# A change to a kernel

A Trainium2 kernel in Tile. Each change is traced through the code before it is run; then its result is given, and at the end why.

## The inputs

From the reference program:

~~~python
D_MODEL = 1024
BATCH = 1
SEQ = 256
DEPTH = 2
CHUNK = 64
N_A_LAYERS = max(1, DEPTH // 2)
N_B_LAYERS = DEPTH - N_A_LAYERS
GLA_HEADS = 4
GLA_DK = D_MODEL // 2 // GLA_HEADS
GLA_DV = D_MODEL // GLA_HEADS
GLA_GATE_RANK = 16
GLA_GATE_TAU = 16.0
GLA_HK = GLA_HEADS * GLA_DK
GLA_HV = GLA_HEADS * GLA_DV
GLA_IN = 2 * GLA_HK + 2 * GLA_HV + GLA_GATE_RANK
DIFF_HEADS = 8
DIFF_DH = D_MODEL // (2 * DIFF_HEADS)
DIFF_DV = 2 * DIFF_DH
DIFF_QK = DIFF_HEADS * DIFF_DH
Q_BLOCK = 128
REL_BUCKETS = 32
REL_MAX_DIST = 128
MOE_GROUPS = 4
MOE_EXPERTS_PER_GROUP = 4
MOE_EXPERTS = MOE_GROUPS * MOE_EXPERTS_PER_GROUP
MOE_TOPK = 2
MOE_FF = D_MODEL // 2
DEEPNORM_ALPHA = (2.0 * DEPTH) ** 0.25
DEEPNORM_BETA = (8.0 * DEPTH) ** -0.25
LN_EPS = 1e-5
NEG_INF = -1e30
D_CONV = 256
CONV_GROUPS = 4
CONV_WIDTH = 3
D_GMLP = 256
GMLP_HEADS = 4
GMLP_HEAD_DIM = D_GMLP // GMLP_HEADS
GMLP_CHUNK = 128
HEAD_DIM = 64
NSA_HEADS = 8
NSA_KV_HEADS = 2
NSA_GROUP = NSA_HEADS // NSA_KV_HEADS
def setup_inputs(seed=0):
    out = dict(first_inputs(seed))
    for name, value in second_inputs(seed + 1).items():
        if name != "x":
            out[name + "_2"] = value
    return out
def setup_inputs(seed=0):
    import zlib
    import numpy as np
    out = dict(_drawn_inputs(seed))
    spreads = {}
    factors = {'b_lam_k1': 8.0, 'b_lam_q2': 8.0, 'b_g_sub': 3.939, 'ck_b1_2': 2.935}
    for name, (base, spread) in spreads.items():
        noise = np.random.default_rng([zlib.crc32(name.encode()), seed]).standard_normal(out[name].shape)
        drawn = base * np.exp(spread * noise) if base else spread * noise
        out[name] = jnp.asarray(drawn.astype(out[name].dtype))
    for name, factor in factors.items():
        out[name] = (out[name] * factor).astype(out[name].dtype)
    return out
~~~

## The kernel

This version passes the check below. Parts that the changes do not touch are left out, as marked.

~~~python
import math
from contextlib import ExitStack
import concourse.bass as bass
import concourse.tile as tile
from concourse import mybir
from concourse.masks import make_identity
from concourse._compat import with_exitstack
F32 = mybir.dt.float32
F32R = mybir.dt.float32r
BF16 = mybir.dt.bfloat16
I32 = mybir.dt.int32
AF = mybir.ActivationFunctionType
# ... lines 13 to 16 left out
P = 128
T = 256
D = 1024
NK = D // P
# ... lines 21 to 37 left out
def block_kernel(ctx: ExitStack, tc: tile.TileContext, A: dict, out: bass.AP, stop=None, cap=CAP):
    nc = tc.nc
    V, S, G, PE = nc.vector, nc.scalar, nc.gpsimd, nc.tensor
    def pool(stack, **kw):
        return stack.enter_context(tc.tile_pool(**kw))
    def phase_pool(stack, name, bufs=1):
        return pool(stack, name=name, bufs=bufs, reuse_waits="tile")
    const = pool(ctx, name="const", bufs=1)
    stream = pool(ctx, name="stream", bufs=1)
    base = pool(ctx, name="base", bufs=1)
    tiny = pool(ctx, name="tiny", bufs=2)
    psum = pool(ctx, name="psum", bufs=2, space=PSUM)
    dram = pool(ctx, name="dram", bufs=1, space=DRAM)
    uid = [0]
    def nm(s):
        uid[0] += 1
        return f"{s}_{uid[0]}"
    def ps(tag):
        return psum.tile([P, 512], F32, tag=tag, name=nm(tag), bufs=4 if tag == "acc" else 2)
    next_unit = [0]
    behind = []
    def unit(sub=V):
# ... lines 60 to 63 left out
        else:
            r = stream.tile([P, UNIT], F32, tag="raw", name=f"raw{u}", bufs=RAW)
            nc.sync.dma_start(r, A["wts"][u])
        hi = stream.tile([P, UNIT], F32R, tag="hi", name=f"hi{u}", bufs=HL)
        lo = stream.tile([P, UNIT], F32R, tag="lo", name=f"lo{u}", bufs=HL)
        for c in range(2):
            s = slice(c * UNIT // 2, (c + 1) * UNIT // 2)
            for ins in split(hi[:, s], lo[:, s], r[:, s], sub):
                queue_behind(ins)
        return hi, lo
    def queue_behind(ins):
        for b in behind:
            if b.ins.engine == ins.ins.engine:
                tc.add_manual_dep(ins.ins, b.ins.name,
                                  mybir.DependencyInfo(mybir.DependencyClass.NoSync, mybir.DependencyReason.DATA),
                                  reason="issue order")
    def mm3(o, lh, ll, rh, rl, start, stop):
        PE.matmul(o, lh, rh, start=start, stop=False)
        PE.matmul(o, lh, rl, start=False, stop=False)
        return PE.matmul(o, ll, rh, start=False, stop=stop)
    def split(hi, lo, src, sub=V):
        return [S.copy(hi, src), sub.tensor_tensor(lo, src, hi, op=ALU.subtract)]
    def row_bcast(eng, dst, src, offset, n):
        eng.dma_start(dst, bass.AP(tensor=src.tensor, offset=src.offset + offset, ap=[[0, dst.shape[0]], [1, n]]))
    x32 = base.tile([P, NK, T], F32, tag="x32", name="x32_0")
    first = stream.tile([P, UNIT], F32, tag="raw", name="raw0", bufs=RAW)
    for q in range(2):
        nc.sync.dma_start(x32[:, q * 4:q * 4 + 4, :], A["xT"][:, q * 4:q * 4 + 4, :])
        nc.sync.dma_start(first[:, q * 1024:q * 1024 + 1024], A["wts"][0][:, q * 1024:q * 1024 + 1024])
    ident = const.tile([P, P], F32, name="ident")
    make_identity(nc, ident)
    io = const.tile([P, P], F32, name="io")
    G.iota(io, pattern=[[1, P]], base=1, channel_multiplier=0, allow_small_or_imprecise_dtypes=True)
# ... lines 97 to 104 left out
    V.tensor_scalar(upper, jp, 0.0, None, op0=ALU.is_gt)
# ... lines 106 to 108 left out
    V.tensor_scalar(lower64, jp, 0.0, None, op0=ALU.is_lt)
# ... lines 110 to 115 left out
    V.tensor_scalar(mask_ge, jp, 0.0, None, op0=ALU.is_ge)
# ... lines 117 to 124 left out
    V.tensor_scalar(cmp_neg, cmp_end, 0.0, NEG, op0=ALU.is_gt, op1=ALU.mult)
    cmp_01 = const.tile([P, 2, 15], F32, name="cmp_01")
    V.tensor_scalar(cmp_01, cmp_end, 0.0, None, op0=ALU.is_le)
    halves_of = const.tile([P, 2, 31], F32, name="halves_of")
    for i in range(2):
        V.tensor_tensor(halves_of[:, i, :], ident[:, i * 64:i * 64 + 31], ident[:, i * 64 + 32:i * 64 + 63], op=ALU.add)
    base_e = const.tile([P, 4], F32, name="base_e")
    G.memset(base_e, math.e)
    def load_router(layer):
        rw = const.tile([P, NK, 20], F32, tag="route_w", name=nm("route_w"))
        rb = const.tile([P, 20], F32, tag="route_b", name=nm("route_b"))
        tc.keep_in_program_order(S.dma_start(rw, A["route_w"][layer]))
        row_bcast(S, rb, A["route_b"], layer * 20, 20)
        return rw, rb
    def rsqrt(dst, var, n):
        t = tiny.tile([P, 4], F32, tag="rs", name=nm("rs"), bufs=4)
        V.tensor_scalar(t[:, :n], var, EPS, None, op0=ALU.add)
        G.tensor_tensor(dst, t[:, :n], mhalf[:, :n], op=ALU.pow)
    def neg_scores(out, neg_max, p, bias):
        V.tensor_tensor_reduce(out, p, bias, scale=-1.0, scalar=3e38, op0=ALU.add, op1=ALU.min, accum_out=neg_max)
    ax = base.tile([P, 2, D], F32, name="ax")
    def new_pair():
        return (base.tile([P, NK, T], F32R, tag="xh", name=nm("xh")),
                base.tile([P, NK, T], F32R, tag="xl", name=nm("xl")))
    ln_idx = [0]
    def load_gb():
        i = ln_idx[0]
        ln_idx[0] += 1
        gb = base.tile([P, 2, D], F32, tag="gb", name=nm("gb"))
# ... lines 154 to 160 stand in the diff
            if tb:
                with tc.issue_after(self.last.ins):
                    return self._high(tb)
            return self._high(tb)
        def _high(self, tb):
            with tc.high_priority(200):
                return self._rows(tb)
        def _rows(self, tb):
            r, accs = ax[:, tb, :], self.accs[tb]
            halves = [slice(h * 512, (h + 1) * 512) for h in range(2)]
            sums = tiny.tile([P, 2], F32, tag="lns", name=nm("lns"))
            sq = tiny.tile([P, 1], F32, tag="lnq", name=nm("lnq"))
            mean = tiny.tile([P, 1], F32, tag="lnm", name=nm("lnm"))
# ... lines 174 to 182 stand in the diff
            with first:
                for h, sl in enumerate(halves):
                    V.scalar_tensor_tensor(accs[h], r[:, sl], mean, self.gb[:, 0, sl], op0=ALU.add, op1=ALU.mult)
            V.tensor_scalar(var, sq, 1.0 / D, EPS, op0=ALU.mult, op1=ALU.add)
            self.alone = [square, G.tensor_tensor(rs, var, mhalf[:, :1], op=ALU.pow)]
            with second:
                for h, sl in enumerate(halves):
                    self.last = V.scalar_tensor_tensor(r[:, sl], accs[h], rs, self.gb[:, 1, sl],
                                                       op0=ALU.mult, op1=ALU.add)
            return r
        def transposed(self, tb, r, put):
            for q in range(2):
                pt = ps("acc")
                for i in range(4):
                    k = q * 4 + i
                    PE.transpose(pt[:, i * P:(i + 1) * P], r[:, k * P:(k + 1) * P], ident)
                last = put((slice(None), slice(q * 4, q * 4 + 4), slice(tb * P, tb * P + P)),
                    pt.rearrange("p (a b) -> p a b", a=4))
            return last
    def ln_to_T(ln):
        pair = new_pair()
        def step(tb, second=None):
            r = ln.rows(tb)
            if second:
                behind[:] = ln.alone[1:]
                second()
            with tc.high_priority(200):
                behind[:] = ln.transposed(tb, r, lambda sl, p: split(pair[0][sl], pair[1][sl], p))
# ... lines 211 to 217 left out
    def mm_B(o, x, u, cb):
        wh, wl = u
        for k in range(NK):
            s = slice(k * 256 + cb * P, k * 256 + cb * P + P)
            mm3(o[:, :T], wh[:, s], wl[:, s], x[0][:, k, :], x[1][:, k, :], k == 0, k == NK - 1)
    def mm_A(o, x, u, tb, half=None, late=False):
        wh, wl = u
        ts_ = slice(tb * P, tb * P + P)
        n = 256 if half is None else 512
        blocks = [(kk, kk + (4 * half if half else 0)) for kk in range(UNIT // n)]
# ... lines 228 to 230 left out
        for i, ((kk, k), (part, w)) in enumerate(terms):
            last = PE.matmul(o[:, :n], x[part][:, k, ts_], w[:, kk * n:kk * n + n],
                             start=i == 0 and blocks[0][1] == 0,
                             stop=i == len(terms) - 1 and blocks[-1][1] == NK - 1)
        return last
    def out_proj(y, us, tb, accs, first=0, start=True, stop=True):
        ts_ = slice(tb * P, tb * P + P)
        for n, (wh, wl) in enumerate(us):
            order = [(kb, h, p) for kb in range(2) for h in range(2) for p in ((0, wh), (0, wl), (1, wh))]
            if n == 0:
                order.sort(key=lambda o: o[2][0])
            if n == len(us) - 1:
                order.sort(key=lambda o: o[1])
            for i, (kb, h, (part, w)) in enumerate(order):
                k = first + n * 2 + kb
                s = slice(kb * 1024 + h * 512, kb * 1024 + h * 512 + 512)
                PE.matmul(accs[h], y[part][:, k, ts_], w[:, s],
                          start=start and n == 0 and not any(o[1] == h for o in order[:i]),
                          stop=stop and n == len(us) - 1 and not any(o[1] == h for o in order[i + 1:]))
    def rows_to_T(r, y, tb, k0, nk, tags):
        for q in range(0, nk, 4):
            n = min(4, nk - q)
            pt = ps(tags[(q // 4) % len(tags)])
            for i in range(n):
                PE.transpose(pt[:, i * P:(i + 1) * P], r[:, (q + i) * P:(q + i + 1) * P], ident)
            sl = (slice(None), slice(k0 + q, k0 + q + n), slice(tb * P, tb * P + P))
            last = split(y[0][sl], y[1][sl], pt[:, :n * P].rearrange("p (a b) -> p a b", a=n))
        return last
    def gla():
        with ExitStack() as st:
# ... lines 261 to 263 left out
            for q in range(4):
                sl = (slice(None), slice(q * 2, q * 2 + 2), slice(None))
                split(x[0][sl], x[1][sl], x32[sl])
            wlr = c.tile([P, NK, 16], F32, name="wlr")
            S.dma_start(wlr, A["gla_lr"])
            wg2 = c.tile([33, 512], F32, name="wg2")
            V.memset(wg2, 0.0)
            S.dma_start(wg2[0:16, :], A["a_w_gate2"][0])
            S.dma_start(wg2[32:33, :], A["a_b_gate"])
# ... lines 273 to 275 left out
            pk = [ps("acc"), ps("acc")]
            for half in range(2):
                for tb in range(2):
                    mm_A(pk[tb], x, us[half], tb, half)
            pl = ps("ma")
            for k in range(NK):
                PE.matmul(pl[:16, :T], wlr[:, k, :], x32[:, k, :], start=k == 0, stop=k == NK - 1)
            S.copy(lrT[0:16, :], pl[:16, :T])
            v = [c.tile([P, D], F32, tag=f"v{tb}", name=f"v{tb}") for tb in range(2)]
            def values(h):
                us = [unit(), unit()]
                po = [ps("ma"), ps("mb")]
                for half in range(2):
                    for tb in range(2):
                        mm_A(po[tb], x, us[half], tb, half)
# ... lines 291 to 294 left out
            y = c.tile([P, 2, D], F32, name="y")
            zs = y[:, 0, :].rearrange("p (a b) -> p a b", a=2)
            t = y[:, 1, :].rearrange("p (a b) -> p a b", a=2)
            for tb in range(2):
                z = ps("acc")
# ... lines 300 to 303 left out
            S.activation(t, t, AF.Exp, scale=-1.0)
# ... lines 305 to 307 left out
            for tb in range(2):
                after = ps("acc")
                PE.matmul(after, lower64, la[:, tb, :], start=True, stop=True)
                S.activation(kd[:, tb, :], after, AF.Exp, scale=1.0 / 16.0)
                V.tensor_tensor(kd[:, tb, :], pk[tb], kd[:, tb, :], op=ALU.mult)
            dec = c.tile([P, 4, 4], F32, name="dec")
            pd = ps("acc")
# ... lines 315 to 318 left out
            S.activation(dec.rearrange("p a b -> p (a b)"), pd[:, :16], AF.Exp, scale=1.0 / 16.0)
# ... lines 320 to 322 left out
            for i in range(2):
                u = unit()
                for cb in range(2):
                    o = ps(("ma", "mb")[cb])
# ... lines 327 to 329 left out
            tc.keep_in_program_order(S.dma_start(ax, A["x"].rearrange("o (t p) d -> p (o t) d", p=P)))
# ... lines 331 to 334 left out
            gb = load_gb()
            sg = c.tile([P, 2, D], F32, name="sg")
# ... lines 337 to 339 left out
            def norm(tb):
                ss = tiny.tile([P, 4], F32, tag="ss", name=nm("ss"))
                rs = tiny.tile([P, 4], F32, tag="rs4", name=nm("rs4"))
                for h in range(4):
                    sl = slice((h % 2) * 256, (h % 2) * 256 + 256)
                    S.activation(y[:, tb, h * 256:(h + 1) * 256], po[tb][h // 2][:, sl], AF.Square, scale=1.0 / 16.0,
                                 accum_out=ss[:, h:h + 1])
                rsqrt(rs, ss, 4)
                V.tensor_tensor(sg[:, tb, :], sg[:, tb, :], gn, op=ALU.mult)
                for h in range(4):
                    sl = slice((h % 2) * 256, (h % 2) * 256 + 256)
# ... lines 351 to 354 left out
            def new_keys(tb):
                for hp in range(2):
                    pkv = [ps(("ma", "mb")[hp]) for _ in range(2)]
                    added[tb, hp] = pkv
                    for i in range(2):
                        h = hp * 2 + i
                        for half in range(2):
                            pt = slice(half * 64, half * 64 + 64)
                            last = PE.matmul(pkv[half][:, i * 256:(i + 1) * 256], kd[pt, tb, h * P:(h + 1) * P],
                                             v[tb][pt, h * 256:(h + 1) * 256], start=True, stop=True)
                return last
            def gate(ch, hf):
                tb, half = divmod(ch, 2)
                if hf == 0:
                    gates[ch] = ps("acc")
                last = mm_A(gates[ch], x, ur[half * 2 + hf], tb, hf)
                if hf == 1:
                    S.activation(sg[:, tb, half * 512:(half + 1) * 512], gates[ch], AF.Silu)
                return last
            def read(ch):
                tb, half = divmod(ch, 2)
                pt = slice(half * 64, half * 64 + 64)
                if half == 0:
                    po[tb] = [ps("acc"), ps("acc")]
                cur = w.tile([P, 4, 256], F32, tag="state", name=nm("state"))
                for hp in range(2):
                    pkv = added[tb, hp][half]
                    if ch == 0:
                        V.tensor_copy(cur[:, hp * 2:hp * 2 + 2, :].rearrange("p a b -> p (a b)"), pkv)
                    else:
                        for i in range(2):
                            h = hp * 2 + i
                            V.scalar_tensor_tensor(cur[:, h, :], state[0][:, h, :], dec[:, h, ch:ch + 1],
                                                   pkv[:, i * 256:(i + 1) * 256], op0=ALU.mult, op1=ALU.add)
                for h in range(4):
                    last = PE.matmul(po[tb][h // 2][pt, (h % 2) * 256:(h % 2) * 256 + 256],
                                     qT[:, h, ch * 64:(ch + 1) * 64], cur[:, h, :], start=True, stop=True)
                state[0] = cur
                return last
            gates, yTs = {}, []
            def turn(tb):
                yT = [c.tile([P, NK, P], F32R, tag=t, name=nm("yT")) for t in (f"v{tb}", ("la", "kd")[tb])]
                yTs.append(yT)
                behind[:] = rows_to_T(y[:, tb, :], yT, 0, 0, NK, ("ma", "mb"))
# ... lines 399 to 402 left out
            last = None
            for piece, *args in pieces:
                with (tc.issue_after(last.ins) if last else ExitStack()):
                    ins = piece(*args)
                last = ins or last
            us += [unit(), unit()]
            accs = []
            for tb in range(2):
                if tb:
                    turn(1)
                accs.append([ps("acc"), ps("acc")])
                out_proj(yTs[tb], us, 0, accs[tb])
            return LN(gb, accs), scratch, router
    def moe(layer, ln, wr, rb):
        XX = new_pair()
        xT = base.tile([P, NK, T], F32, tag="x32", name=nm("x32"))
        Xr = [[t[:, tb * 4:(tb + 1) * 4, :].rearrange("p a b -> p (a b)") for tb in range(2)] for t in XX]
        with ExitStack() as st:
            c = phase_pool(st, f"moe{layer}")
            w = phase_pool(st, f"moew{layer}", 2)
            sel_iota = io
            if cap != P:
                sel_iota = c.tile([P, P], F32, name="sel_iota")
                V.tensor_copy(sel_iota, io)
                V.memset(sel_iota[:, cap:], -1.0)
            oh = c.tile([P, 2, 4], F32, name="oh")
            posp = c.tile([P, 2, 4], F32, name="posp")
# ... lines 430 to 432 left out
            cnti = c.tile([P, 1], I32, name="cnti")
            def first_max(eq, val, mx):
                m = tiny.tile([P, 1], F32, tag="fm", name=nm("fm"))
                V.tensor_scalar(eq, val, mx, None, op0=ALU.is_equal)
                V.tensor_tensor(eq, eq, rev, op=ALU.mult)
                V.reduce_max(m, eq, axis=AX)
                return V.tensor_scalar(eq, eq, m, None, op0=ALU.is_equal)
            routed, chosen = {}, []
            def logits(tb):
                pl = ps("ma")
                for k in range(NK):
                    PE.matmul(pl[:, :20], xT[:, k, tb * P:(tb + 1) * P], wr[:, k, :], start=k == 0, stop=k == NK - 1)
                return pl
            def route(tb, pl):
                lg = c.tile([P, 20], F32, name=nm("lg"))
                V.tensor_tensor(lg, pl[:, :20], rb, op=ALU.add)
# ... lines 449 to 451 left out
                pp = ps("ma")
                for t in range(tb + 1):
                    PE.matmul(pp[:, 0:4], upper if t == tb else ones, oh[:, t, :], start=t == 0, stop=t == tb)
                V.scalar_tensor_tensor(posp[:, tb, :], pp[:, 0:4], 1.0, oh[:, tb, :], op0=ALU.add, op1=ALU.mult)
                routed[tb] = (lg, gmax)
            def slots(tb, g):
                return V.tensor_scalar(Pm[:, tb, g, :], sel_iota, posp[:, tb, g:g + 1], None, op0=ALU.is_equal)
            def weigh(tb):
# ... lines 460 to 481 left out
                V.scalar_tensor_tensor(pr2, oh1, -2.0, pr, op0=ALU.mult, op1=ALU.add)
                V.reduce_max(m2, pr2, axis=AX)
                first_max(oh2, pr2, m2)
                V.tensor_tensor(oh1, oh1, oh2, op=ALU.add)
                V.tensor_tensor(m1, m1, m2, op=ALU.add)
# ... lines 487 to 492 left out
            def group_weights(Pg, g, tag, bank="acc"):
                p = ps(bank)
                for tb in range(2):
                    PE.matmul(p[:, 0:4], Pg(tb).bitcast(F32), comb[:, tb, g, :], start=tb == 0, stop=tb == 1)
                cs = w.tile([P, 4], F32, tag="cs" + tag, name=nm("cs"))
                V.tensor_copy(cs, p[:, 0:4])
                return cs
            def group_PT(Pg, tag, bank="acc"):
                p = ps(bank)
                for tb in range(2):
                    PE.transpose(p[:, tb * P:(tb + 1) * P], Pg(tb).bitcast(F32), ident)
                PT = w.tile([P, T], F32R, tag="PT" + tag, name=nm("PT"))
                S.copy(PT, p[:, :T])
                return PT
            def gather(Pg, rows, banks=("acc", "acc")):
                p = [ps(banks[h]) for h in range(2)]
                for h in range(2):
                    sl = slice(h * 512, (h + 1) * 512)
                    for tb in range(2):
                        for i in range(2):
                            PE.matmul(p[h], Pg(tb), Xr[i][tb][:, sl], start=tb + i == 0, stop=tb + i == 2)
                    (S.copy if h == 0 else V.tensor_copy)(rows[:, sl], p[h])
            def gathered_T(rows, put, banks=("acc", "acc")):
                for h in range(2):
                    pt = ps(banks[h])
                    for j in range(4):
# ... lines 519 to 542 stand in the diff
                        sl = slice(h * 512, (h + 1) * 512)
                        V.tensor_tensor(ax[:, tb, sl], ax[:, tb, sl], res[tb][h], op=ALU.add)
            def hidden_T(h):
                p = ps("acc")
                for i in range(4):
                    PE.transpose(p[:, i * P:(i + 1) * P], h[:, i * P:(i + 1) * P], ident)
                return hidden_parts(p)
            def hidden_parts(p):
                hh = w.tile([P, 4, P], F32R, tag="hh", name=nm("hh"))
                hl = w.tile([P, 4, P], F32R, tag="hl", name=nm("hl"))
# ... lines 553 to 562 stand in the diff
                        order.sort(key=lambda o: o[1])
                    for fb, half in order:
                        f = n * 2 + fb
                        s = slice(fb * 1024 + half * 512, fb * 1024 + half * 512 + 512)
                        mm3(ycur[0][half], hh[:, f, :], hl[:, f, :], dh[:, s], dl[:, s],
                            e % 4 == 0 and f == 0, e % 4 == 3 and f == 3)
                if e % 4 == 3 and PT is not None:
                    add(scatter(PT, *y_parts(ycur[0], *y_tile())))
            middle = []
            def GU(xg, tag, us=None):
                o = ps(tag)
                for half in range(2):
                    wh, wl = us[half] if us else unit()
                    terms = [(kk, p) for kk in range(4) for p in ((0, wh), (0, wl), (1, wh))]
                    if us:
                        terms.sort(key=lambda t: t[1][0])
                    for i, (kk, (part, weights)) in enumerate(terms):
                        last = PE.matmul(o, xg[part][:, half * 4 + kk, :], weights[:, kk * 512:kk * 512 + 512],
                                  start=half == 0 and i == 0, stop=half == 1 and i == len(terms) - 1)
                    middle[half:] = [last]
                return o
            def prepare(g):
                Pg = lambda tb: Pm[:, tb, g, :]
                if g:
                    for tb in range(2):
                        slots(tb, g)
                rows = base.tile([P, D], F32, tag="x32", name=nm("xrow"))
                gather(Pg, rows)
                return rows, Pg
            gathered = []
            def prepared(rows, Pg):
                res = [w.tile([P, NK, P], F32R, tag=f"xg{i}", name=nm("xg")) for i in range(2)]
                def put(ks, p):
                    gathered[:] = split(res[0][:, ks, :], res[1][:, ks, :], p)
                gathered_T(rows, put)
                return res, Pg
            u0 = [unit(G)]
            lgs = []
            def parts(tb, sub, *ahead):
                behind[:] = ahead
                for ins in split(Xr[0][tb], Xr[1][tb], ax[:, tb, :], sub):
                    queue_behind(ins)
            for tb in range(2):
                with tc.high_priority(200):
                    r = ln.rows(tb)
                    if tb:
                        parts(0, G, *ln.alone)
                    act = ln.transposed(tb, r, lambda sl, p: S.copy(xT[sl], p))
                    if tb:
                        with tc.issue_after(ln.last.ins):
                            route(0, lgs[0])
                            slots(0, 0)
                        behind[:] = chosen
                        u0.append(unit())
                    lgs.append(logits(tb))
            parts(1, G, act)
            with tc.high_priority(200):
                route(1, lgs[1])
                slot = slots(1, 0)
            behind[:] = [act, slot]
# ... lines 623 to 628 stand in the diff
                if e % 4 == 0:
                    xg, Pg = nxt
                pg_ = GU(xg, "ma", None if e else u0)
                with tc.issue_after(middle[0].ins):
                    if e == 0:
                        for tb in range(2):
                            weigh(tb)
                            queue_behind(S.mul(ax[:, tb, :], ax[:, tb, :], ALPHA))
                        pc = ps("acc")
                        for tb in range(2):
                            PE.matmul(pc[:, 0:4], ones, oh[:, tb, :], start=tb == 0, stop=tb == 1)
                        V.reduce_max(cnt, pc[:, 0:4], axis=AX)
                        V.tensor_copy(cnti, cnt)
                    if e % 4 == 0:
                        cs = group_weights(Pg, g, "")
                        PT = group_PT(Pg, "")
                if pend:
                    hT = hidden_T(pend[1])
                sgt = w.tile([P, 512], F32, tag="sg", name=nm("sg"))
                S.activation(sgt, pg_, AF.Silu)
                if e % 4 == 3 and g < 3:
                    nxt = prepare(g + 1)
                pu_ = GU(xg, "mb")
                h = w.tile([P, 512], F32, tag="h", name=nm("h"))
# ... lines 653 to 710 stand in the diff
        c = base.tile([32, 2048], F32, tag="gb", name="relb")
        tab, oneh, rows = c[:, 0:8], c[:, 512:896], c[0:8, 1024:1408]
        tc.keep_in_program_order(S.dma_start(tab, A["rel_table"]))
        S.dma_start(oneh, A["buckets"])
        p = ps("acc")
        PE.matmul(p[0:8, :384], tab, oneh, start=True, stop=True)
        S.copy(rows, p[0:8, :384])
        S.dma_start(once, rows)
        S.dma_start(scratch, bass.AP(tensor=once.tensor, offset=once.offset, ap=[[0, P], [384, 8], [1, 384]]))
        return scratch
    def diff(scratch, ln):
        x, ln_step = ln_to_T(ln)
        with ExitStack() as st:
            c = phase_pool(st, "diff")
            w = phase_pool(st, "diffw", 2)
            Tb = c.tile([P, 8, 256], F32, name="Tb")
            ks = [c.tile([P, 2, 2, T], F32, tag=f"ks{hq}", name=f"ks{hq}") for hq in range(2)]
            qz = {}
            wTs = c.tile([P, 8, 3, P], F32, name="wTs")
            v = c.tile([P, 2, D], F32, name="v")
            def proj_v(h, lead=None):
                us = [unit()]
                if not lead:
                    us.append(unit(G))
                for tb in range(2):
                    if lead:
                        lead(tb, None if tb else lambda: us.append(unit(G)))
                    o = ps("acc")
                    for half in range(2):
                        mm_A(o, x, us[half], tb, half, lead is not None and half == 0)
                    last = S.copy(v[:, tb, h * 512:(h + 1) * 512], o)
                return tc.issue_after(last.ins)
# ... lines 743 to 745 left out
            with after:
                S.dma_start(Tb, bass.AP(tensor=scratch.tensor, offset=scratch.offset + 127,
                                        ap=[[8 * 384 - 1, P], [384, 8], [1, 256]]))
                for i, n in enumerate(("b_lam_q1", "b_lam_k1", "b_lam_q2", "b_lam_k2")):
                    row_bcast(S, lm[:, i, :], A[n], 0, 64)
                row_bcast(S, gsub, A["b_g_sub"], 0, P)
            V.memset(Tb[0:64, :, 192:256], NEG)
            lsum = c.tile([P, 2], F32, name="lsum")
            for i in range(2):
                lsc = w.tile([P, 64], F32, tag="lsc", name=nm("lsc"))
                V.scalar_tensor_tensor(lsc, lm[:, 2 * i, :], 1.0, lm[:, 2 * i + 1, :], op0=ALU.mult, op1=ALU.mult,
                                       accum_out=lsum[:, i:i + 1])
# ... lines 758 to 760 left out
            V.tensor_scalar(lam, lam, LAMBDA_INIT, None, op0=ALU.add)
            V.tensor_scalar(gsub, gsub, 1.0 - LAMBDA_INIT, None, op0=ALU.mult)
            def proj_qk(i, j, cb, u):
                o = ps("acc")
                mm_B(o, x, u, cb)
                if i % 2 == 0:
# ... lines 767 to 770 left out
                    for par in range(2):
                        rows = slice(par * 64, par * 64 + 64)
                        S.mul(qz[j, i // 2][rows, par, cb, :], o[rows, :T], 0.125)
                else:
                    copy = V.tensor_copy if (i, j) == (3, 1) else S.copy
                    copy(ks[j][:, i // 2, cb, :], o[:, :T])
# ... lines 777 to 781 left out
            def fill_v(tb):
                if tb == 0:
                    held["v"] = [unit(), unit()]
                o = ps("acc")
                for half in range(2):
                    mm_A(o, x, held["v"][half], tb, half)
                S.copy(v[:, tb, 512:1024], o)
            xs = base.tile([P, 2 * D], F32, tag="x32", name=nm("xs"))
            waiting = [xs[:, 1024:1280], xs[:, 1280:1536], xs[:, 0:512], xs[:, 512:1024]]
            sums = [c.tile([P, 2], F32, name=f"sum{n}") for n in range(4)]
            prs = {}
            def scores(hq, t, i):
                qb, first = t // 2, hq * 4 + t % 2
                nk = P * (qb + 1)
                if i == 0:
                    pr, sm = waiting[t].rearrange("p (a b) -> p a b", a=2), sums[t]
# ... lines 798 to 801 left out
                p = ps("ma")
                for o in range(2):
                    PE.matmul(p[:, o * nk:(o + 1) * nk], qz[hq, i][:, t % 2, o, qb * P:(qb + 1) * P],
                              ks[hq][:, i, o, :nk], start=True, stop=True)
                for o in range(2):
                    neg_scores(pr[:, o, :], mx[:, o:o + 1], p[:, o * nk:(o + 1) * nk], Tb[:, first + 2 * o, 256 - nk:])
                for o in range(2):
                    S.activation(pr[:, o, :], pr[:, o, :], AF.Exp, scale=-1.0, bias=mx[:, o:o + 1],
                                 accum_out=sm[:, o:o + 1])
                V.reciprocal(sm, sm)
                if i == 1:
                    V.tensor_scalar(sm, sm, lam, None, op0=ALU.mult)
                    for o in range(2):
                        act = S.activation(pr[:, o, :], pr[:, o, :], AF.Copy, scale=sm[:, o:o + 1])
                        last = V.scalar_tensor_tensor(pr[:, o, :], waiting[t].rearrange("p (a b) -> p a b", a=2)[:, o, :],
                                               sums[t][:, o:o + 1], pr[:, o, :], op0=ALU.mult, op1=ALU.subtract)
                    prs[hq, t] = pr
                    return [act, last]
            def weights_T(hq, t, bank="mb"):
# ... lines 821 to 824 left out
                for i in range(n):
                    last = PE.transpose(pt[:, i * P:(i + 1) * P],
                                        pr[:, i // (qb + 1), (i % (qb + 1)) * P:(i % (qb + 1) + 1) * P], ident)
                S.copy(wTs[:, first:first + 3:2, qb:qb + qb + 1, :],
                       pt[:, :n * P].rearrange("p (a b c) -> p a b c", a=2, b=qb + 1))
                return tc.issue_after(last.ins)
            gb = load_gb()
            router = load_router(1)
            yh = [Tb[:, 0:4, :].rearrange("p (a b) c -> p a (b c)", a=2), xs.rearrange("p (a b) -> p a b", a=4)[:, 0:2, :]]
            yTs = []
            def values(hq, bank):
                p = [ps(bank), ps(bank)]
                for qb in range(2):
                    for i in range(4):
                        h = hq * 4 + i
                        for kb in range(qb + 1):
                            last = PE.matmul(p[qb][:, i * P:(i + 1) * P], wTs[:, h, qb + kb, :],
# ... lines 842 to 844 left out
                    for i in range(4):
                        S.activation(yh[hq][:, qb, i * P:(i + 1) * P], p[qb][:, i * P:(i + 1) * P], AF.Square,
                                     scale=128.0 ** -0.5, accum_out=ss[:, i:i + 1])
                    rsqrt(rs, ss, 4)
                    for i in range(4):
                        V.scalar_tensor_tensor(yh[hq][:, qb, i * P:(i + 1) * P], p[qb][:, i * P:(i + 1) * P],
                                               rs[:, i:i + 1], gsub, op0=ALU.mult, op1=ALU.mult)
                return tc.issue_after(last.ins)
            def values_T(hq):
                yTs.append([c.tile([P, 4, T], F32R, tag=f"ks{hq}", name=f"yh{hq}"),
                            c.tile([P, 4, T], F32R, tag="qz", name=f"yl{hq}", bufs=2)])
                for qb in range(2):
                    last = rows_to_T(yh[hq][:, qb, :], yTs[hq], qb, 0, 4, ("mb",))
# ... lines 858 to 885 left out
            accs = [[ps("acc"), ps("acc")] for _ in range(2)]
# ... lines 887 to 907 left out
    def ffn(ln):
        x, ln_step = ln_to_T(ln)
        with ExitStack() as st:
# ... lines 911 to 913 left out
                return (w.tile([P, T], F32R, tag="hh", name=nm("hh"), bufs=4),
                        w.tile([P, T], F32R, tag="hl", name=nm("hl"), bufs=4))
            def down(f, hT, dw, tb):
                fb = f % 2
                for h in range(2):
                    s = slice(fb * 1024 + h * 512, fb * 1024 + h * 512 + 512)
                    mm3(accs[tb][h], hT[0][:, tb * P:(tb + 1) * P], hT[1][:, tb * P:(tb + 1) * P],
                        dw[0][:, s], dw[1][:, s], f == 0, f == nf - 1)
# ... lines 922 to 931 left out
            def rows_gu(ug, uu, tb, late=False):
                pg, pu = ps("ma"), ps("mb")
                mm_A(pg, x, ug, tb, None, late)
                mm_A(pu, x, uu, tb)
                with tc.high_priority(400):
                    sg = w.tile([P, 256], F32, tag="sg", name=nm("sg"))
# ... lines 938 to 941 left out
            def rows_T(h, hTs, tb, tag):
# ... lines 943 to 946 left out
                for fb in range(2):
                    last = split(hTs[fb][0][:, ts_], hTs[fb][1][:, ts_], pt[:, fb * P:(fb + 1) * P])
# ... lines 949 to 954 left out
            gb = load_gb()
            accs = [[ps("acc") for _ in range(2)] for _ in range(2)]
# ... lines 957 to 961 left out
            for pair in range(1, FF_PAIRS - 1):
                ug, uu = unit(), unit()
                dw = None
                for fb in range(2):
                    f = pair * 2 + fb
                    pg, pu = ps("ma"), ps("mb")
                    mm_B(pg, x, ug, fb)
                    mm_B(pu, x, uu, fb)
                    sg = w.tile([P, T], F32, tag="sg", name=nm("sg"))
# ... lines 971 to 973 left out
                    hT = h_pair(f)
# ... lines 975 to 994 left out
    def mixer(l, ln):
        x, ln_step = ln_to_T(ln)
        with ExitStack() as st:
# ... lines 998 to 1022 left out
                o = ps("ma")
                mm_A(o, x, us[0], tb, None, True)
                S.copy(vv[:, tb, :], o[:, :256])
                pgs.append(ps("mb"))
# ... lines 1027 to 1033 left out
            for i in range(2):
                o = ps(("ma", "mb")[i])
                mm_B(o, x, uc, i)
                for par in range(2):
                    rows = slice(par * 64, par * 64 + 64)
                    for g in range(2):
                        a = o[g * 64:(g + 1) * 64, par:T]
                        src = bass.AP(tensor=a.tensor, offset=a.offset, ap=[a.ap[0], [16, 2], [2, 8], [16, 15]])
# ... lines 1042 to 1055 left out
                o = ps("acc")
# ... lines 1057 to 1060 left out
                p = ps("ma")
# ... lines 1062 to 1072 left out
                p = ps("mb")
# ... lines 1074 to 1084 left out
                o = ps("acc")
# ... lines 1086 to 1092 left out
            p = ps("acc")
# ... lines 1094 to 1100 left out
            p = ps("acc")
# ... lines 1102 to 1111 left out
                o = ps("acc")
# ... lines 1113 to 1137 left out
            p = ps("ma")
# ... lines 1139 to 1144 left out
            p = ps("mb")
# ... lines 1146 to 1156 left out
                o = ps("acc")
# ... lines 1158 to 1162 left out
                    p = ps("acc")
# ... lines 1164 to 1181 left out
                pc = ps("ma")
# ... lines 1183 to 1200 left out
                pt = ps("mb")
# ... lines 1202 to 1209 left out
            def scores(n):
# ... lines 1211 to 1214 left out
                p = [ps("ma"), ps("ma")]
# ... lines 1216 to 1222 left out
                for g in range(2):
# ... lines 1224 to 1230 left out
                    for i in range(per):
                        S.activation(pr3[:, i, :], pr3[:, i, :], AF.Exp, scale=-1.0, bias=mx[:, i:i + 1],
                                     accum_out=ss[:, i:i + 1])
# ... lines 1234 to 1241 left out
                pt = ps("mb")
# ... lines 1243 to 1252 left out
                    oacc[qb] = ps("acc").rearrange("p (a b) -> p a b", a=4)
# ... lines 1254 to 1263 left out
            gb = load_gb()
# ... lines 1265 to 1288 left out
            accs = [[None, None], [None, None]]
            def out_part(tb, h, k):
                if k == 0:
                    accs[tb][h] = ps("acc")
# ... lines 1293 to 1338 left out
    try:
# ... lines 1340 to 1356 left out
        for tb in range(2):
            r = ln.rows(tb)
            for h in range(2):
                sl = slice(h * 512, (h + 1) * 512)
# ... lines 1361 to 1363 left out
def _layout(inputs):
# ... lines 1365 to 1369 left out
    def halves(w):
        n = w.shape[1] // 512
        return w.reshape(2, 4, P, n, 512).transpose(3, 0, 2, 1, 4).reshape(2 * n, P, UNIT)
    def rows(w):
# ... lines 1374 to 1418 left out
    at = 0
# ... lines 1420 to 1463 left out
def kernel(**inputs):
# ... lines 1465 to 1469 left out
    A = {k[3:]: nc.dram_tensor(k, a.shape, mybir.dt.from_np(a.dtype), kind="ExternalInput").ap()
# ... lines 1471 to 1476 left out
~~~

## The check

Each version is built for the chip and then run in the instruction-level simulator with its race detector on. The run must end, and the outputs must be finite and agree with the reference within bounds. A version can fail by a data race, a semaphore race, a deadlock, NaN or inf, wrong values, a read of memory that it has not written, or a refusal by the build. The simulator fills memory that was never written with NaN and refuses most reads of bytes that still belong to an earlier tile. Tile gives a tile its slot at its first write; tiles of one tag take their slots in the order in which the code first writes them, while other ready work may be reordered; a deadlock over slots is found when the kernel is built.

## Change 1, to the kernel above

~~~diff
--- before.py
+++ after.py
@@ -154,7 +154,8 @@
         row_bcast(S, gb.rearrange("p a b -> p (a b)"), A["lnp"], i * 2 * D, 2 * D)
         return gb
     class LN:
-        def __init__(self, gb, accs, scale=1.0, ahead=()):
+        def __init__(self, gb, accs, scale=1.0, ahead=(), then=None):
+            self.then = then
             self.gb, self.accs, self.scale = gb, accs, scale
             self.last, self.ahead = None, ahead
         def rows(self, tb):
@@ -174,9 +175,10 @@
             var = tiny.tile([P, 1], F32, tag="lnv", name=nm("lnv"))
             rs = tiny.tile([P, 1], F32, tag="rstd", name=nm("rstd"))
             unread = base.tile([P, D], BF16, tag="unread", name=nm("unread"))
-            for h, sl in enumerate(halves):
-                V.scalar_tensor_tensor(r[:, sl], accs[h], self.scale, r[:, sl], op0=ALU.mult, op1=ALU.add,
-                                       accum_out=sums[:, h:h + 1])
+            with tc.issue_after(self.then.ins) if self.then else ExitStack():
+                for h, sl in enumerate(halves):
+                    V.scalar_tensor_tensor(r[:, sl], accs[h], self.scale, r[:, sl], op0=ALU.mult, op1=ALU.add,
+                                           accum_out=sums[:, h:h + 1])
             V.tensor_scalar(mean, sums[:, 0:1], sums[:, 1:2], -1.0 / D, op0=ALU.add, op1=ALU.mult)
             square = S.activation(unread, r, AF.Square, bias=mean, accum_out=sq)
             first, second = [tc.issue_after(i.ins) for i in self.ahead] if self.ahead and tb == 0 else [ExitStack()] * 2
@@ -519,24 +521,25 @@
                         k = h * 4 + j
                         PE.transpose(pt[:, j * P:(j + 1) * P], rows[:, k * P:(k + 1) * P], ident)
                     put(slice(h * 4, h * 4 + 4), pt.rearrange("p (a b) -> p a b", a=4))
-            hidden_last = []
+            hidden_last, y_last = [], []
             def y_parts(yacc, yh, yl):
                 for h in range(2):
                     sl = slice(h * 512, (h + 1) * 512)
-                    split(yh[:, sl], yl[:, sl], yacc[h])
+                    y_last[:] = split(yh[:, sl], yl[:, sl], yacc[h])
                 return yh, yl
             def y_tile():
                 t = base.tile([P, 2, D], F32R, tag="x32", name=nm("yhl"))
                 return t[:, 0, :], t[:, 1, :]
             def scatter(PT, yh, yl, banks=("acc", "acc")):
-                res = []
+                res = [[ps(banks[h]) for h in range(2)] for tb in range(2)]
                 for tb in range(2):
-                    res.append([ps(banks[h]) for h in range(2)])
                     for h in range(2):
-                        sl = slice(h * 512, (h + 1) * 512)
-                        PE.matmul(res[tb][h], PT[:, tb * P:(tb + 1) * P], yh[:, sl], start=True, stop=False)
-                        PE.matmul(res[tb][h], PT[:, tb * P:(tb + 1) * P], yl[:, sl], start=False, stop=True)
+                        put_back(res[tb][h], PT, tb, yh, yl, h)
                 return res
+            def put_back(o, PT, tb, yh, yl, h):
+                sl = slice(h * 512, (h + 1) * 512)
+                PE.matmul(o, PT[:, tb * P:(tb + 1) * P], yh[:, sl], start=True, stop=False)
+                return PE.matmul(o, PT[:, tb * P:(tb + 1) * P], yl[:, sl], start=False, stop=True)
             def add(res):
                 for tb in range(2):
                     for h in range(2):
@@ -553,10 +556,12 @@
                 hidden_last[:] = split(hh.rearrange("p a b -> p (a b)"), hl.rearrange("p a b -> p (a b)"), p)
                 return hh, hl
             ycur = [None]
-            def down(e, hh, hl, PT):
+            def down(e, hh, hl, PT, between=None):
                 if e % 4 == 0:
                     ycur[0] = [ps("acc"), ps("acc")]
                 for n in range(2):
+                    if n and between:
+                        between()
                     dh, dl = unit()
                     order = [(fb, half) for fb in range(2) for half in range(2)]
                     if e == 15 and n == 1:
@@ -623,6 +628,52 @@
             gb = load_gb()
             nxt = prepared(*prepare(0))
             behind[:] = [act, gathered[1]]
+            def overflow(h):
+                n_max = nc.values_load(cnti[0:1, 0:1], min_val=0, max_val=T)
+                with tc.If(n_max > cap):
+                    for g in range(4):
+                        Pf = c.tile([P, 2, P], F32R, tag="Pf", name=nm("Pf"))
+                        io2 = w.tile([P, P], F32, tag="sg", name=nm("io2"))
+                        V.tensor_scalar(io2, io, float(cap), None, op0=ALU.add)
+                        for tb in range(2):
+                            V.tensor_scalar(Pf[:, tb, :], io2, posp[:, tb, g:g + 1], None, op0=ALU.is_equal)
+                        Pg = lambda tb: Pf[:, tb, :]
+                        cs = group_weights(Pg, g, "f", "ma")
+                        PT = group_PT(Pg, "f", "mb")
+                        x32g = c.tile([P, NK, P], F32, tag="x32g", name=nm("x32g"))
+                        rows = c.tile([P, D], F32, tag="wt", name=nm("wt"))
+                        gather(Pg, rows, ("ma", "mb"))
+                        gathered_T(rows, lambda ks, p: V.tensor_copy(x32g[:, ks, :], p), ("ma", "mb"))
+                        yacc = [ps("acc"), ps("acc")]
+                        for e in range(g * 4, g * 4 + 4):
+                            gu = []
+                            for which in range(2):
+                                o = ps(("ma", "mb")[which])
+                                src = (A["moe_w_gate"], A["moe_w_up"])[which]
+                                for k in range(NK):
+                                    wt = c.tile([P, D], F32, tag="wt", name=nm("wt"))
+                                    nc.sync.dma_start(wt[:, :512], src[layer, e, k * P:(k + 1) * P, :])
+                                    PE.matmul(o, x32g[:, k, :], wt[:, :512], start=k == 0, stop=k == NK - 1)
+                                gu.append(o)
+                            sgt = w.tile([P, 512], F32, tag="sg", name=nm("sg"))
+                            S.activation(sgt, gu[0], AF.Silu)
+                            hf = c.tile([P, D], F32, tag="wt", name=nm("hf"))
+                            V.scalar_tensor_tensor(hf[:, :512], sgt, cs[:, e % 4:e % 4 + 1], gu[1], op0=ALU.mult, op1=ALU.mult)
+                            p = ps("ma")
+                            for i in range(4):
+                                PE.transpose(p[:, i * P:(i + 1) * P], hf[:, i * P:(i + 1) * P], ident)
+                            hT = w.tile([P, 4, P], F32, tag="sg", name=nm("hTf"))
+                            V.tensor_copy(hT.rearrange("p a b -> p (a b)"), p)
+                            for f in range(4):
+                                wt = c.tile([P, D], F32, tag="wt", name=nm("wt"))
+                                nc.sync.dma_start(wt, A["moe_w_down"][layer, e, f * P:(f + 1) * P, :])
+                                for half in range(2):
+                                    PE.matmul(yacc[half], hT[:, f, :], wt[:, half * 512:(half + 1) * 512],
+                                              start=e % 4 == 0 and f == 0, stop=e % 4 == 3 and f == 3)
+                        t = [w.tile([P, D], F32R, tag=f"xg{i}", name=nm("yf")) for i in range(2)]
+                        add(scatter(PT, *y_parts(yacc, *t), ("ma", "mb")))
+                return hidden_T(h)
+            rest = []
             pend = None
             for e in range(16):
                 g = e // 4
@@ -653,58 +704,21 @@
                 V.scalar_tensor_tensor(h, sgt, cs[:, e % 4:e % 4 + 1], pu_, op0=ALU.mult, op1=ALU.mult)
                 if e % 4 == 3 and g < 3:
                     nxt = prepared(*nxt)
-                if pend:
+                if e == 15:
+                    down(pend[0], *hT, None, lambda: rest.append(overflow(h)))
+                elif pend:
                     down(pend[0], *hT, pend[2])
                 pend = (e, h, PT)
-            hT = hidden_T(pend[1])
-            down(15, *hT, None)
+            down(15, *rest[0], None)
             behind[:] = hidden_last
             y = y_parts(ycur[0], *y_tile())
-            n_max = nc.values_load(cnti[0:1, 0:1], min_val=0, max_val=T)
-            with tc.If(n_max > cap):
-                for g in range(4):
-                    Pf = c.tile([P, 2, P], F32R, tag="Pf", name=nm("Pf"))
-                    io2 = w.tile([P, P], F32, tag="h", name=nm("io2"))
-                    V.tensor_scalar(io2, io, float(cap), None, op0=ALU.add)
+            accs = [[ps("acc") for h in range(2)] for tb in range(2)]
+            with ExitStack() as order:
+                for h in range(2):
                     for tb in range(2):
-                        V.tensor_scalar(Pf[:, tb, :], io2, posp[:, tb, g:g + 1], None, op0=ALU.is_equal)
-                    Pg = lambda tb: Pf[:, tb, :]
-                    cs = group_weights(Pg, g, "f", "ma")
-                    PT = group_PT(Pg, "f", "mb")
-                    x32g = c.tile([P, NK, P], F32, tag="x32g", name=nm("x32g"))
-                    rows = c.tile([P, D], F32, tag="wt", name=nm("wt"))
-                    gather(Pg, rows, ("ma", "mb"))
-                    gathered_T(rows, lambda ks, p: V.tensor_copy(x32g[:, ks, :], p), ("ma", "mb"))
-                    yacc = [ps("acc"), ps("acc")]
-                    for e in range(g * 4, g * 4 + 4):
-                        gu = []
-                        for which in range(2):
-                            o = ps(("ma", "mb")[which])
-                            src = (A["moe_w_gate"], A["moe_w_up"])[which]
-                            for k in range(NK):
-                                wt = c.tile([P, D], F32, tag="wt", name=nm("wt"))
-                                nc.sync.dma_start(wt[:, :512], src[layer, e, k * P:(k + 1) * P, :])
-                                PE.matmul(o, x32g[:, k, :], wt[:, :512], start=k == 0, stop=k == NK - 1)
-                            gu.append(o)
-                        sgt = w.tile([P, 512], F32, tag="sg", name=nm("sg"))
-                        S.activation(sgt, gu[0], AF.Silu)
-                        h = w.tile([P, 512], F32, tag="h", name=nm("h"))
-                        V.scalar_tensor_tensor(h, sgt, cs[:, e % 4:e % 4 + 1], gu[1], op0=ALU.mult, op1=ALU.mult)
-                        p = ps("ma")
-                        for i in range(4):
-                            PE.transpose(p[:, i * P:(i + 1) * P], h[:, i * P:(i + 1) * P], ident)
-                        hT = w.tile([P, 4, P], F32, tag="sg", name=nm("hTf"))
-                        V.tensor_copy(hT.rearrange("p a b -> p (a b)"), p)
-                        for f in range(4):
-                            wt = c.tile([P, D], F32, tag="wt", name=nm("wt"))
-                            nc.sync.dma_start(wt, A["moe_w_down"][layer, e, f * P:(f + 1) * P, :])
-                            for half in range(2):
-                                PE.matmul(yacc[half], hT[:, f, :], wt[:, half * 512:(half + 1) * 512],
-                                          start=e % 4 == 0 and f == 0, stop=e % 4 == 3 and f == 3)
-                    t = [w.tile([P, D], F32R, tag=f"xg{i}", name=nm("yf")) for i in range(2)]
-                    add(scatter(PT, *y_parts(yacc, *t), ("ma", "mb")))
-            accs = scatter(pend[2], *y)
-        return LN(gb, accs)
+                        last = put_back(accs[tb][h], PT, tb, *y, h)
+                        order.enter_context(tc.issue_after(last.ins))
+        return LN(gb, accs, then=y_last[1])
     def rel_bias():
         once = dram.tile([8, 384], F32, name="bias_once")
         scratch = dram.tile([P, 8, 384], F32, name="bias_dram")
~~~

### Trace

1. Inventory.
 - Hunk 1: `LN.__init__` gains `then=None`.
 - Hunk 2: the two `scalar_tensor_tensor` ops of `_rows` sit under `tc.issue_after(self.then.ins)` when `then` is set.
 - Hunk 3: `y_parts` records its splits in `y_last`. `scatter` makes four PSUM tiles first, and `put_back` holds the two matmuls.
 - Hunk 4: `down` takes `between`, called before the second `unit()`.
 - Hunk 5: the overflow `If` becomes `overflow(h)`, ending in `hidden_T(h)`. `io2` moves from tag "h" to "sg", and the hidden rows move from tag "h" to `hf` in tag "wt".
 - Hunk 6: at e=15, `down(14)` calls overflow between its halves. The last scatter runs half by half into four "acc" tiles, and `then=y_last[1]`.

2. Hunks 1 and 2. Is `then` an instruction that can precede the LN? `split` returns `[S.copy, sub.tensor_tensor]` with `sub=V`, so `y_last[1]` is a VectorE subtract. `_rows` traces VectorE ops, so the NoSync edges lie on one engine. The overflow's `y_parts` also writes `y_last`, with instructions inside the `If`. The later `y = y_parts(ycur[0], *y_tile())` overwrites the list before `LN(gb, accs, then=y_last[1])` indexes it. The subtract for half 1 reads `yacc[1]` and nothing of the LN, so the edge makes no cycle. LNs built without `then` take `ExitStack()`.

3. Hunk 3, scatter with acc banks (groups 0 to 2). Do four early `ps("acc")` calls take four slots too soon? A slot is given at first write, and first writes still go tb0 h0, tb0 h1, tb1 h0, tb1 h1, which is also the old order. At e=12, `down(11)` has finished its group and `y_parts` has read both `ycur` banks. The next `ycur` comes with `down(12)` at e=13. Four slots hold four tiles until `add` reads them. In the overflow the banks are ma, mb, ma, mb: two of each tag, both with two slots. Earlier gu and transpose tiles there have been read. This closes.

4. Hunk 4 and the call. At e=15 `pend` is (14, h14, PT), so `down(14, *hT, None, lambda: ...)` runs. Since 14 % 4 is 2, `ycur` is neither renewed nor evacuated, and dropping `PT` changes nothing. Trip n=0 does its unit and matmuls with no `between`; n=1 calls it first. The lambda reads moe's `h`, bound a few lines earlier to the e=15 tile and written by the `scalar_tensor_tensor` into `h`. The later `for h in range(2)` rebinds it only after the call. `rest[0]` is the (hh, hl) pair returned through `hidden_parts`, so `down(15, *rest[0], None)` unpacks correctly.

5. Are names inside `overflow` shadowing moe's? `PT`, `cs`, `rows`, `Pg`, `e` and `g` are assigned there, hence local. The final `put_back(..., PT, ...)` therefore uses the PT set at e=12, the same object as the former `pend[2]`. `Pg` closes over the local `Pf` and is used in the same trip.

6. PSUM slots around the `If`. Live "acc" tiles: `ycur` two, open accumulations. The transposed h14 tile is released after its split into hh and hl. Inside, `yacc` takes the other two: four of four. Is another acc asked for before `yacc` frees? `group_weights` uses "ma", `group_PT` "mb", `gather` and `gathered_T` ma/mb, gu ma/mb, `p` ma, scatter ma/mb. No. Per g, `y_parts` reads `yacc` before the next g claims two. After the `If`, `hidden_T(h)` needs one: three of four.

7. Does an open accumulation in `ycur` survive the starts inside the `If`? The Trainium skill's PSUM page says that a `first_mm` clears bits over its own 2 KiB bank in the quadrants written. Each `ps` tile is [P, 512] fp32, exactly one bank, so `yacc` and the ma/mb tiles cannot clear the bits of `ycur`. The add for e=14, n=1 continues on intact bits.

8. SBUF slots. Tag "sg", two slots: `sgt` of e=15 is read by the h multiply before the `If`. Inside, `io2`, `sgt` and `hTf` follow in turn. `io2` is done once Pf is written; `sgt` is read into `hf` before `hTf` comes; `hTf` is read by the down matmuls. At most two are live. Tag "h" now keeps h15 alive across the `If` with nothing else claiming it there.

9. Tag "wt" comes from `c`, bufs=1. One slot serves `rows`, sixteen gate/up loads, `hf` and four down loads. Could `hf` hold the slot while something it needs waits for it? `hf` needs `sgt`, `cs` and `gu[1]`, all complete when the up trip k=7 matmul has read its `wt`. The slot then goes to `hf`, four transposes read `hf[:, :512]`, `hTf` is copied, and the first down load takes the slot. It is a straight chain. Only columns 0:512 of `hf` are written, and only those are read. The transposes take fp32 with fp32 `ident`, as h did. No size grows: `hf` has the shape of the existing `wt`.

10. Tags hh/hl, two slots: h14's pair is live until `down(14)` n=1; h15's pair takes the second slot. The pair of e=13 was last read by `down(13)` at e=14. This fits. Tag xg, two slots: the group-3 xg had its last read in `GU(xg, "mb")` at e=15, before the `If`, so the `yf` tiles find space.

11. Data read by the early `If`. `cnti` is written at e=0, `posp` by the two `route` calls and `comb` by weigh; Xr comes from XX, whose tags are next claimed by a later `new_pair`. All precede e=15. `add` on `ax` follows the scaling by ALPHA at e=0 and group 2's add at e=12, and the LN reads `ax` last. Only the order of fp32 additions stays to compare, and that is unchanged: groups 0 to 2, overflow, then group 3 through the LN.

12. Stream and `behind`. Units after the `If` now include three of this phase. Their edges from `queue_behind` point at instructions before the `If`, so direction is forward in time. `hidden_last` is finally set by `hidden_T(h)`, after the `If`, and installed after `down(15)`. No instruction before the `If` waits on it. `between()` is called under no `issue_after` or `high_priority`.

13. Final scatter. First writes go [0][0], [1][0], [0][1], [1][1]. Two acc slots are free beside `ycur`, once hidden_T's tile is split. The first two need only half 0 of y. The third waits for a `ycur` bank, freed by `split` of half 0; the fourth for the other, freed by half 1. Neither split waits for a scatter, so there is no slot cycle. The nested `issue_after` edges follow this same PE order. `then` keeps LN's VectorE ops behind the half-1 subtract. Each `accs[tb][h]` gets yh then yl for its own slice, start then stop, so values match the old scatter.

14. Weighing. The riskiest change is the `If` amid an open accumulation with all four acc slots used; the bank-per-tile shape and `("ma", "mb")` arguments close it. The one-slot `hf` chain closes too. Forecast: the version passes. The residual doubt is how the builder treats the moved `If`, which no printed line turns into a fault.

Verdict before the run: it passes the check (chance of passing: 83 in 100).

### Result

The version deadlocked.

~~~text
DeadlockException: Deadlock detected!
Tile gb_823_5231 (needed by I-5232, InstDMACopy from kernel.py::87) is waiting for a slot of tag 'gb' of pool 'base' (bufs=1); all of that tag's slots are held by gb_90_1064.
Tile acc_308_3525 (needed by I-3483, BassTileConditionalBlock from kernel.py::633) is waiting for a slot of tag 'acc' of pool 'psum' (bufs=4); only 2 of that tag's slots are held (by acc_280_3177, acc_281_3178), but this control-flow block can't start until as many are free as its body uses.
Tile raw117_5454 (needed by I-5455, InstDMACopy from kernel.py::66) is waiting for a slot of tag 'raw' of pool 'stream' (bufs=5); all of that tag's slots are held by raw112_5077, raw113_5101, raw114_5237, raw115_5302, raw116_5371.
If the tiles on a line above must be live at the same time, raise bufs= for their tag or give some of them another tag.
  line 1487, in kernel: with tile.TileContext(nc, schedule_with_timeline_sim=True) as tc:
~~~

## Trying a fix

The second line of the message names the fault. The conditional block waits with only two of four "acc" slots held, by acc_280 and acc_281, likely the open `ycur` pair. The block must find free, at its start, as many slots as its body uses. Inside, `yacc = [ps("acc"), ps("acc")]` runs for each of four groups: eight tiles, so likely all four slots are asked for, although one pair is needed at a time. Hunk 5 moved this block before `ycur` is evacuated, leaving two. The waits on "gb" and "raw" likely follow from it. A repair must make the body name two "acc" tiles. One pair before the group loop does so; more bufs would need PSUM beyond the eight banks already given out. No other "acc" tile is made inside.

~~~diff
--- before.py
+++ after.py
@@ -632,4 +632,5 @@
                 n_max = nc.values_load(cnti[0:1, 0:1], min_val=0, max_val=T)
                 with tc.If(n_max > cap):
+                    yacc = [ps("acc"), ps("acc")]
                     for g in range(4):
                         Pf = c.tile([P, 2, P], F32R, tag="Pf", name=nm("Pf"))
@@ -645,5 +646,4 @@
                         gather(Pg, rows, ("ma", "mb"))
                         gathered_T(rows, lambda ks, p: V.tensor_copy(x32g[:, ks, :], p), ("ma", "mb"))
-                        yacc = [ps("acc"), ps("acc")]
                         for e in range(g * 4, g * 4 + 4):
                             gu = []
~~~

The body now uses two "acc" tiles, and two slots are free beside `ycur`. Each group restarts both accumulations with `start=e % 4 == 0 and f == 0`, and Tile makes that write wait for the former group's `y_parts` reads, so the values stay the same. The "ma" and "mb" tiles of e=15 are read before the block. The remaining risk is another tag's count or the final scatter's slot order, which this deadlock may have hidden. Chance of passing: 84 in 100.

The patched version passed the check.

The pass confirms that one pair of "acc" tiles lets the block start; the earlier body's exact need stays unprinted. The patch cures the fault for the check and keeps the early overflow. The early overflow gives up a second pair between overflow groups. One correction: "Hunk 5 moved this block" names the wrong hunk; the call `lambda: rest.append(overflow(h))` is in Hunk 6. The line on "acc" is the second of the lines that begin with "Tile", and the third of the message. "A repair must make the body name two "acc" tiles" was also too strict: the kernel before the change passes with the larger body, because its block stands where `ycur` can be released first. Whether the run entered the body is not shown, and the patched version was not run on a chip.

## Why change 1 failed

The deciding rule comes from the message: where the held slots of a tag belong to tiles that the body does not use, a control-flow block is admitted whole, once as many slots of that tag are free as its body uses. That a small live peak does not help is inferred from the patch: by the code order two "acc" tiles of the body were live at once before it and after it, and only the number of tiles that the body makes has changed.

The slots could not come back first. `ycur` is released by `y_parts(ycur[0], *y_tile())`, which needs `down(15, *rest[0], None)` and so `hidden_T(h)`. Its `p = ps("acc")` follows the body's "acc" tiles in code order. The block thus waited on what must follow it.

In the earlier passing kernel `y = y_parts(ycur[0], *y_tile())` stood before the `If`, so `ycur` could be released first.

On a chip. The build stops while the instructions are being ordered, so no program exists and nothing reaches a chip.

The trace in hindsight. Step 6 went wrong: "Inside, `yacc` takes the other two: four of four". It counted tiles live at one moment and assumed that slots are taken one tile at a time inside the block, as in straight-line code. Its sentence "`y_parts` reads `yacc` before the next g claims two" holds for the order inside the body, but it does not lower what the block needs free at its start.

The printed `for g in range(4)` under `with tc.If(n_max > cap):` shows `yacc` made anew in each trip, and the moved call shows `ycur` still open. Comparing the old place, after `y_parts`, with the new one exposes the lost free slots, although the admission rule appears only in the message.

Step 14 came close, naming "the `If` amid an open accumulation with all four acc slots used", then closed it by the bank shape and the `("ma", "mb")` arguments, which do not cover `yacc`. Step 7's bank argument concerns accumulation bits, not slots.

To carry over. When a Tile control-flow block stands at a point where slots of a tag that its body also uses are still held by tiles that the body does not use, compare the slots left free with the number of tiles of that tag that the whole body makes, not with its live peak, and check whether the holders can be released before the block.
